# A change to a kernel

A Trainium2 kernel in Tile. Each change is traced through the code before it is run; then its result is given, and at the end why.

## The inputs

From the reference program:

~~~python
D_MODEL = 1024
BATCH = 1
SEQ = 1024
DEPTH = 1
GRID_W = 64
CTX_LEN = 256
MIX_WIDTH = D_MODEL
POOL_WIDTH = MIX_WIDTH // 2
N_POOL_GROUPS = 4
POOL_GROUP_DIM = POOL_WIDTH // N_POOL_GROUPS
POOL_WINDOWS = (2, 4, 8, 16)
ATTN_WIDTH = MIX_WIDTH - POOL_WIDTH
N_HEADS = 8
HEAD_DIM = ATTN_WIDTH // N_HEADS
NA_KH = 8
NA_KW = 16
NA_QB = 16
NA_KB = 32
NA_NCB = GRID_W // NA_QB
D_FF = 4 * D_MODEL
N_MOD = 6
EPS = 1e-6
kernel_name = 'hybrid_pool_natten_dit_block'
_drawn_inputs = setup_inputs
def setup_inputs(seed: int = 0) -> dict:
    key = jax.random.key(seed)
    ks = jax.random.split(key, 17)
    D = D_MODEL
    nrm = jax.random.normal
    return {
        'x': nrm(ks[0], (BATCH, SEQ, D), jnp.float32),
        'c': nrm(ks[1], (BATCH, D), jnp.float32),
        'ctx': nrm(ks[2], (BATCH, CTX_LEN, D), jnp.float32),
        'c_ctx': nrm(ks[3], (D,), jnp.float32),
        'w_mod': nrm(ks[4], (DEPTH, D, N_MOD * D), jnp.float32) * (0.5 * D ** -0.5),
        'b_mod': nrm(ks[5], (DEPTH, N_MOD * D), jnp.float32) * 0.02,
        'g_pre_mix': 1.0 + 0.1 * nrm(ks[6], (DEPTH, D), jnp.float32),
        'g_post_mix': 1.0 + 0.1 * nrm(ks[7], (DEPTH, D), jnp.float32),
        'g_pre_mlp': 1.0 + 0.1 * nrm(ks[8], (DEPTH, D), jnp.float32),
        'g_post_mlp': 1.0 + 0.1 * nrm(ks[9], (DEPTH, D), jnp.float32),
        'w_in': nrm(ks[10], (DEPTH, D, POOL_WIDTH + 3 * ATTN_WIDTH), jnp.float32) * D ** -0.5,
        'pool_w': nrm(ks[11], (DEPTH, N_POOL_GROUPS, POOL_GROUP_DIM, POOL_GROUP_DIM), jnp.float32) * POOL_GROUP_DIM ** -0.5,
        'pool_scale': 1.0 + 0.1 * nrm(ks[12], (DEPTH, POOL_WIDTH), jnp.float32),
        'rpb': 0.1 * nrm(ks[13], (DEPTH, N_HEADS, 2 * NA_KH - 1, 2 * NA_KW - 1), jnp.float32),
        'w_out': nrm(ks[14], (DEPTH, MIX_WIDTH, D), jnp.float32) * MIX_WIDTH ** -0.5,
        'w_mlp_in': nrm(ks[15], (DEPTH, D, D_FF), jnp.float32) * D ** -0.5,
        'w_mlp_out': nrm(ks[16], (DEPTH, D_FF, D), jnp.float32) * D_FF ** -0.5,
    }
def setup_inputs(seed=0):
    import zlib
    import numpy as np
    out = dict(_drawn_inputs(seed))
    spreads = {}
    factors = {'rpb': 8.0}
    for name, (base, spread) in spreads.items():
        noise = np.random.default_rng([zlib.crc32(name.encode()), seed]).standard_normal(out[name].shape)
        drawn = base * np.exp(spread * noise) if base else spread * noise
        out[name] = __import__('jax').numpy.asarray(drawn.astype(out[name].dtype))
    for name, factor in factors.items():
        out[name] = (out[name] * factor).astype(out[name].dtype)
    return out
~~~

## The kernel

This version passes the check below. Parts that the changes do not touch are left out, as marked.

~~~python
from contextlib import ExitStack, contextmanager
import numpy as np
import concourse.bass as bass
import concourse.tile as tile
from concourse import mybir
from concourse.masks import make_identity
from concourse._compat import with_exitstack
F32 = mybir.dt.float32
F32R = mybir.dt.float32r
AF = mybir.ActivationFunctionType
ALU = mybir.AluOpType
PSUM = bass.MemoryType.PSUM
DRAM = bass.MemoryType.DRAM
P = 128
D = 1024
KT = D // P
SEQ = 1024
NT = SEQ // P
CTX = 256
GW = 64
NH = 8
HD = 64
KH, KW = 8, 16
ROWS = SEQ // GW
DFF = 4096
EPS = 1e-6
WINDOWS = (2, 4, 8, 16)
BIG = 3.0e38
QR, QC = 16, 8
NM = GW // QC
NLOC = 3 * P
NKEY = NLOC + CTX
TR, TC = 31, 31
ULEN = QR * TC - 7
def _mask_table():
    m = np.zeros((P, 2, 3, QR, QC), np.float32)
    kr, kc = np.arange(QR)[:, None], np.arange(QC)[None, :]
    for q in range(P):
        r, c = QR - 1 - q // QC, QC - 1 - q % QC
        rs = min(max(r - KH // 2, 0), ROWS - KH)
        for i in range(3):
            rel = QC * (i - 1) + kc - c
            row = (kr >= rs) & (kr < rs + KH) & (kc >= 0)
            m[q, 0, i] = np.where(row, 0.0, BIG)
            m[q, 1, i] = np.where(row & (rel >= -(KW // 2)) & (rel < KW // 2), 0.0, BIG)
    return m.reshape(P, 2 * NLOC)
def _edge_table():
    e = np.zeros((len(WINDOWS), 16), np.float32)
    for g, w in enumerate(WINDOWS):
        lo, hi = w // 2, w - 1 - w // 2
        for i in range(lo):
            e[g, i] = 1.0 / (i + hi + 1)
        for i in range(hi):
            t = SEQ - hi + i
            e[g, 8 + i] = 1.0 / (SEQ - (t - lo))
    return e.reshape(1, -1)
def _pick_table():
    e = np.zeros((P, 4), np.float32)
    for w in range(2):
        for v in range(2):
            e[32 * w + v, 2 * w + v] = e[64 + 32 * w + v, 2 * w + v] = 1.0
    return e
@with_exitstack
def hybrid_block(ctx, tc, x, ctx_in, w_mod, b_mod, gp1, gp2, w_in, pool_w, rpb, w_out, w1, w2, vectors,
# ... lines 65 to 67 left out
    const = ctx.enter_context(tc.tile_pool(name="const", bufs=1))
    wraw = ctx.enter_context(tc.tile_pool(name="wraw", bufs=4))
    whl = ctx.enter_context(tc.tile_pool(name="whl", bufs=8))
    act = ctx.enter_context(tc.tile_pool(name="act", bufs=33))
    small = ctx.enter_context(tc.tile_pool(name="small", bufs=1))
    dram = ctx.enter_context(tc.tile_pool(name="dram", bufs=1, space=DRAM))
    def cst(name, shape, dt=F32):
        return const.tile(shape, dt, tag=name, name=name)
    def sm(name, n, bufs=1):
        return small.tile([P, n], F32, tag=name.split("_")[0], name=name, bufs=bufs)
    def page(name, dt=F32):
        return act.tile([P, 1024], dt, tag="pg", name=name)
    @contextmanager
    def in_order(*engines):
        block = nc.cur_bb
        n = len(block.bb.instructions)
        last = {}
        yield last
        assert nc.cur_bb is block
        for i in block.bb.instructions[n:]:
            if i.engine in engines:
                if i.engine in last:
                    tc.add_manual_dep(i, last[i.engine].name,
                                      mybir.DependencyInfo(mybir.DependencyClass.NoSync, mybir.DependencyReason.DATA),
                                      reason="order")
                last[i.engine] = i
    tiles = lambda a: a.rearrange("(r m c) d -> m r c d", r=QR, m=NM)
    xg, og = tiles(x), tiles(out)
    ident = cst("ident", [P, P])
    make_identity(nc, ident)
    ones = cst("ones", [P, P])
    nc.vector.memset(ones, 1.0)
    nhalf = cst("nhalf", [P, 1])
    nc.vector.memset(nhalf, -0.5)
    def mean_square(junk, src, ms):
        nc.scalar.activation(junk, src, AF.Square, scale=D ** -0.5, accum_out=ms)
    def rsqrt_of(name, ms, more=None):
        v = sm(f"v{name}", 1, 4)
        if more is None:
            nc.vector.tensor_scalar_add(v, ms, EPS)
        else:
            nc.vector.scalar_tensor_tensor(v, ms, EPS, more, add, add)
        r = sm(f"r{name}", 1, 4)
        nc.gpsimd.tensor_tensor(r, v, nhalf, ALU.pow)
        return r
    def split(src, hi, lo):
        nc.scalar.copy(hi, src)
        nc.vector.tensor_tensor(lo, src, hi.bitcast(F32), sub)
    def load(name, src):
        raw = wraw.tile([P, 1024], F32, tag="raw", name=f"{name}w")
        nc.sync.dma_start(raw.rearrange("p (a b) -> p a b", b=src.shape[-1]), src)
        return raw
    def high_low(name, raw):
        hi = whl.tile([P, 1024], F32R, tag="hl", name=f"{name}h")
        lo = whl.tile([P, 1024], F32R, tag="hl", name=f"{name}l")
        split(raw, hi, lo)
        return hi, lo
    def weights(name, src):
        return high_low(name, load(name, src))
    def pair(w, kk, c0, n):
        return w[2 * kk * P : (2 * kk + 2) * P, c0 : c0 + n].rearrange("(a p) f -> p a f", p=P)
    def wk(w, k, lo, c, n):
        return w[k // 2][lo][:, (k % 2) * 512 + c : (k % 2) * 512 + c + n]
    def three(ps, ahi, alo, bhi, blo, first, last, more=False):
        nc.tensor.matmul(ps, ahi, bhi, start=first, stop=False, skip_group_check=more)
        nc.tensor.matmul(ps, ahi, blo, start=False, stop=False, skip_group_check=more)
        nc.tensor.matmul(ps, alo, bhi, start=False, stop=last, skip_group_check=more)
    def modulated(tmp, name, src, scale, shift, hi, lo, n, on_act=False):
        h = tmp.tile([P, 512], F32, tag="t", name=f"{name}t")
        if on_act:
            nc.scalar.activation(h[:, :n], src, AF.Identity, bias=shift, scale=scale)
            nc.scalar.copy(hi, h[:, :n])
        else:
            nc.scalar.activation(hi, src, AF.Identity, bias=shift, scale=scale)
            nc.vector.tensor_scalar(h[:, :n], src, scale, shift, mul, add)
        nc.vector.tensor_tensor(lo, h[:, :n], hi.bitcast(F32), sub)
    def mod_sum(name, c, alloc, sT):
        acc = alloc(f"acc{name}")
        nc.gpsimd.memset(acc, 0.0)
        nc.gpsimd.dma_start(acc[0:1, :], b_mod[c * D : (c + 1) * D].rearrange("(o d) -> o d", o=1))
        yield acc
        for k in range(KT):
            w = load(f"wm{name}_{k}", w_mod[k * P : (k + 1) * P, c * D : (c + 1) * D])
            nc.vector.scalar_tensor_tensor(acc, w, sT[:, k : k + 1], acc, mul, add)
            yield acc
    def mod_gate(name, acc, gp, bank):
        g = load(f"gp{name}", gp.rearrange("(o d) -> o d", o=1).to_broadcast([P, D]).rearrange("p (a b) -> p a b", a=2))
        for h in range(2):
            hs = slice(h * 512, (h + 1) * 512)
            ps = bank(f"pg{name}{h}")
            nc.tensor.matmul(ps, ones, acc[:, hs], start=True, stop=True)
            nc.vector.tensor_tensor(acc[:, hs], ps, g[:, hs], mul)
    def mod_column(name, acc, bank):
        ps = bank(f"pc{name}")
        for k in range(KT):
            nc.tensor.matmul(ps[:, k : k + 1], acc[:, k * P : (k + 1) * P], ones[:, 0:1], start=True, stop=True)
        return ps[:, :KT]
    gates = {}
    def gate_page(name):
        g = page(f"G{name}")
        nc.sync.dma_start(g, gates[name].to_broadcast([P, D]))
        return g
    sx = cst("sx", [P, KT])
    a2, s2 = cst("a2", [P, KT]), cst("s2", [P, KT])
    with tc.tile_pool(name="ps1", bufs=8, space=PSUM) as ps1, tc.tile_pool(name="tmp1", bufs=3) as tmp:
        def bank(name):
            return ps1.tile([P, 512], F32, tag="mm", name=name)
        def once(name, shape):
            return tmp.tile(shape, F32, tag=name, name=name, bufs=1)
        ET = mybir.EngineType
# ... lines 178 to 183 left out
        def token_tile(name, src):
            t = page(name)
            nc.sync.dma_start(t, src)
            return t
        def mod_load(q, kh, w):
            src = w_mod[:, w * D + q * 256 : w * D + (q + 1) * 256].rearrange("(h k p) f -> h p k f", p=P, h=2)
            t = page(f"wm{q}_{kh}_{w}")
            nc.sync.dma_start(t.rearrange("p (k f) -> p k f", k=4), src[kh])
            return t
        xn = [token_tile(f"x{n}", x[n * P : (n + 1) * P, :]) for n in range(NT)]
        wm, raw_k = [], []
        for q in range(4):
            raw_k.append(load(f"wk{q}", pair(w_in, q, 1024, 512)))
            wm.append([[mod_load(q, kh, w) for w in range(2)] for kh in range(2)])
        cp = [token_tile(f"c{i}", ctx_in[i * P : (i + 1) * P, :]) for i in range(2)]
        nc.vector.tensor_scalar_add(b_sc, b_sc, 1.0)
# ... lines 200 to 209 left out
        def squares(name, t):
            jk = page(f"jk{name}")
            ms = sm(f"ms_{name}", 1, 4)
            mean_square(jk, t, ms)
            inverse[name] = rsqrt_of(f"t_{name}", ms)
        def normalised(name, t):
            nc.vector.tensor_scalar_mul(t, t, inverse[name])
        xT = [None] * KT
        def turned(pts, n):
            for k in range(KT):
                nc.tensor.transpose(pts[k][:, (n % 4) * P : (n % 4 + 1) * P], xn[n][:, k * P : (k + 1) * P], ident)
        def by_bands(pts, h):
            for k in range(KT):
                if xT[k] is None:
                    xT[k] = page(f"xT{k}")
                to = xT[k].rearrange("p (m r c) -> p m r c", m=NM, r=QR)[:, :, 8 * h : 8 * h + 8]
                (nc.vector.tensor_copy if k % 2 else nc.scalar.copy)(
                    to, pts[k].rearrange("p (r m c) -> p m r c", m=NM, c=QC))
        for h in range(2):
            pts = [bank(f"pxt{h}_{k}") for k in range(KT)]
            if h == 0:
                squares("x0", xn[0])
            for n in range(4 * h, 4 * h + 4):
# ... lines 233 to 235 left out
                normalised(f"x{n}", xn[n])
                turned(pts, n)
            if h == 0:
                squares("x5", xn[5])
# ... lines 240 to 242 left out
        def mod_rows(q):
            pm = bank(f"pm{q}")[:, :256]
            for k in range(KT):
                for w in range(2):
                    c = 2 * (k % 2) + w
                    o = (k % 4) * 256
                    nc.tensor.matmul(pm[32 * c : 32 * c + 32, :], sT[:, k, :], wm[q][k // 4][w][:, o : o + 256],
                                     start=(k < 2), stop=(k >= KT - 2))
            mr = tmp.tile([P, 256], F32, tag="mrow", name=f"mrow{q}", bufs=2)
            nc.scalar.copy(mr, pm)
            return mr
        def shift_scale(q, mr):
            pt = bank(f"pmt{q}")
            for j in range(2):
                nc.tensor.matmul(pt[:, 4 * j : 4 * j + 4], mr[:, j * P : (j + 1) * P], pck, start=True, stop=True)
            pv = pt[:, :8].rearrange("p (j w v) -> p w v j", w=2, v=2)
            hs = slice(2 * q, 2 * q + 2)
            for v in range(2):
                nc.vector.tensor_tensor(a1[v][:, hs], pv[:, 1, v], b_sc[:, hs], add)
                nc.vector.tensor_tensor(a1[v][:, hs], a1[v][:, hs], g1c[:, hs], mul)
                nc.vector.tensor_tensor(s1[v][:, hs], pv[:, 0, v], b_sh[:, hs], add)
        hx = [[None] * KT for _ in range(2)]
        def latent(b, k):
            src = xT[k][:, b * 512 : (b + 1) * 512]
            h = page(f"hx{b}_{k}", F32R)
            modulated(tmp, f"hx{b}_{k}", src, a1[0][:, k : k + 1], s1[0][:, k : k + 1], h[:, :512], h[:, 512:], 512,
                      on_act=(b == 1))
            hx[b][k] = h
        def feature_group(ps, w, c, b, ks):
            for k in ks:
                h = hx[b][k]
                three(ps, wk(w, k, 0, c, P), wk(w, k, 1, c, P), h[:, :512], h[:, 512:], k == 0, k == KT - 1)
        wgt = []
        kT = [None] * 4
        pks = [[bank(f"pk{j}_{b}") for j in range(4 if b == 0 else 2)] for b in range(2)]
        def some_keys(b, js, k):
            for j in js:
                feature_group(pks[b][j], wgt, j * P, b, (k,))
        def kept_keys(b, j):
            if kT[j] is None:
                kT[j] = page(f"kT{j}")
            nc.scalar.copy(kT[j][:, b * 512 : (b + 1) * 512], pks[b][j])
        def latents(q):
            for b in range(2):
                for k in (2 * q, 2 * q + 1):
                    latent(b, k)
        wgt.append(high_low("wk0", raw_k[0]))
        shift_scale(0, mod_rows(0))
        latents(0)
        for q in range(4):
            some_keys(0, range(4), 2 * q)
            if q < 3:
                mr = mod_rows(q + 1)
                wgt.append(high_low(f"wk{q + 1}", raw_k[q + 1]))
            some_keys(0, range(4), 2 * q + 1)
            if q < 3:
# ... lines 299 to 313 left out
        for k in range(KT):
            for i in range(2):
                o = (k % 2) * 256 + i * P
                nc.tensor.transpose(pct[k // 2][:, o : o + P], cp[i][:, k * P : (k + 1) * P], ident)
        hc = []
        for k in range(KT):
# ... lines 320 to 322 left out
            modulated(tmp, f"hc{k}", pct[k // 2][:, (k % 2) * 256 : (k % 2) * 256 + 256], a1[1][:, k : k + 1],
                      s1[1][:, k : k + 1], hp[:, o : o + 256], hp[:, o + 256 : o + 512], 256,
                      on_act=True)
            hc.append((hp[:, o : o + 256], hp[:, o + 256 : o + 512]))
        for k in range(5, KT):
            some_keys(1, (2, 3), k)
# ... lines 329 to 331 left out
        def background(n=1):
            for _ in range(n):
                while rest:
                    try:
                        next(rest[0])
                        break
                    except StopIteration:
                        rest.pop(0)
        def mod_row(name, c, gp):
            for acc in mod_sum(name, c, page, sx):
                yield
            mod_gate(name, acc, gp, bank)
            gates[name] = dram.tile([1, D], F32, tag=f"g{name}", name=f"g{name}")
            nc.sync.dma_start(gates[name], acc[0:1, :])
        def mod_features(name, c, use):
            for acc in mod_sum(name, c, page, sx):
                yield
            use(mod_column(name, acc, bank))
        rest.append(mod_features("sh", 3, lambda p: nc.vector.tensor_copy(s2, p)))
        rest.append(mod_features("sc", 4, lambda p: nc.vector.scalar_tensor_tensor(a2, p, 1.0, g2c, add, mul)))
        rest.append(mod_row("a", 2, gp1))
        rest.append(mod_row("b", 5, gp2))
        def in_group(name, c0):
            return [weights(f"{name}{kk}", pair(w_in, kk, c0, 512)) for kk in range(KT // 2)]
        def token_group(ps, w, hk):
            for k in range(KT):
                hi, lo = hk(k)
                three(ps, hi, lo, wk(w, k, 0, 0, 512), wk(w, k, 1, 0, 512), k == 0, k == KT - 1)
# ... lines 360 to 364 left out
        for i in range(2):
            ps = bank(f"pkc{i}")
            token_group(ps, wgt, ctx_tok(i))
            if i:
                wgt = [high_low(f"wv{kk}", raw_v[kk]) for kk in range(KT // 2)]
            nc.scalar.copy(kct[:, i], ps)
        startup.close()
        with tc.issue_after(last[ET.DVE]):
            background(4)
        vcp = page("vc")
        for i in range(2):
            ps = bank(f"pvc{i}")
            token_group(ps, wgt, ctx_tok(i))
            nc.scalar.copy(vcp[:, i * 512 : (i + 1) * 512], ps)
            background()
            pt = bank(f"pkct{i}")
            for j in range(4):
                nc.tensor.transpose(pt[:, j * P : (j + 1) * P], kct[:, i, j * P : (j + 1) * P], ident)
            nc.scalar.copy(kcp.rearrange("p (j i t) -> p i j t", j=4, i=2)[:, i],
                               pt.rearrange("p (j t) -> p j t", j=4))
        kc = kcp.rearrange("p (j t) -> p j t", j=4)
        vp = [page(f"v{i}") for i in range(4)]
        for m in range(NM):
            ps = bank(f"pv{m}")
            token_group(ps, wgt, lat_tok(m // 4, m % 4))
            nc.scalar.copy(vp[m // 2][:, (m % 2) * 512 : (m % 2) * 512 + 512], ps)
            background(3)
        vb = [vp[m // 2][:, (m % 2) * 512 : (m % 2) * 512 + 512] for m in range(NM)]
        wgt = in_group("wu", 0)
        pwt = once("pwt", [P, 4, P])
# ... lines 395 to 398 left out
        def pooled(g):
            up, w = yT[g], WINDOWS[g]
            lo, hi = w // 2, w - 1 - w // 2
            bufs = [page(f"sa{g}"), page(f"sb{g}")]
            cur, span, i = up, 1, 0
            while span < w:
                nxt = bufs[i % 2]
                i += 1
                n = SEQ - 2 * span + 1
                nc.vector.tensor_tensor(nxt[:, :n], cur[:, :n], cur[:, span : span + n], add)
                cur, span = nxt, 2 * span
            ed = tmp.tile([P, 16], F32, tag="ed", name=f"ed{g}", bufs=2)
            nc.vector.reduce_sum(ed[:, 0:1], up[:, 0 : hi + 1], axis=mybir.AxisListType.X)
            for q in range(1, lo):
                nc.vector.tensor_tensor(ed[:, q : q + 1], ed[:, q - 1 : q], up[:, hi + q : hi + q + 1], add)
            if hi:
                nc.vector.reduce_sum(ed[:, 7 + hi : 8 + hi], up[:, SEQ - 1 - lo : SEQ], axis=mybir.AxisListType.X)
            for q in range(hi - 2, -1, -1):
                t = SEQ - hi + q
                nc.vector.tensor_tensor(ed[:, 8 + q : 9 + q], ed[:, 9 + q : 10 + q], up[:, t - lo : t - lo + 1], add)
            dp = bufs[i % 2]
            nc.vector.scalar_tensor_tensor(dp[:, lo : SEQ - hi], cur[:, : SEQ - w + 1], 1.0 / w,
                                           up[:, lo : SEQ - hi], mul, sub)
            nc.vector.tensor_tensor(ed[:, :lo], ed[:, :lo], edg[:, g, :lo], mul)
            nc.vector.tensor_tensor(dp[:, :lo], ed[:, :lo], up[:, :lo], sub)
            if hi:
                nc.vector.tensor_tensor(ed[:, 8 : 8 + hi], ed[:, 8 : 8 + hi], edg[:, g, 8 : 8 + hi], mul)
                nc.vector.tensor_tensor(dp[:, SEQ - hi :], ed[:, 8 : 8 + hi], up[:, SEQ - hi :], sub)
            return dp
        def pool_out(g, dp):
            dv = dp.rearrange("p (r m c) -> p m r c", r=QR, m=NM)
            for b in range(2):
                ps = bank(f"py{g}_{b}")
                nc.tensor.matmul(ps, pwt[:, g, :], dv[:, 4 * b : 4 * b + 4], start=True, stop=True)
                nc.scalar.activation(yT[g][:, b * 512 : (b + 1) * 512], ps, AF.Identity, scale=pscol[:, g : g + 1])
        for g in range(4):
            up = page(f"u{g}")
            for b in range(2):
                ps = bank(f"pu{g}_{b}")
                feature_group(ps, wgt, g * P, b, range(KT))
                nc.scalar.copy(up.rearrange("p (r m c) -> p m r c", r=QR, m=NM)[:, 4 * b : 4 * b + 4],
                                   ps.rearrange("p (m r c) -> p m r c", m=4, r=QR))
            yT.append(up)
            dT.append(pooled(g))
            if g:
                pool_out(g - 1, dT[g - 1])
        tabs, msk = [], []
        def mask_page():
            mskp = page("msk")[:, : 2 * NLOC]
            nc.sync.dma_start(mskp, mask)
            msk.append(mskp.rearrange("p (a i r c) -> p a i r c", a=2, i=3, r=QR))
            for i in range(2):
                tabs.append([page(f"tab{i}{e}") for e in range(2)])
                for t in tabs[i]:
                    nc.gpsimd.memset(t[:, NLOC:NKEY], 0.0)
        def tables(j):
            u = page(f"U{j}").rearrange("p (e t) -> p e t", e=2)
            for e in range(2):
                base = rpb.offset + (2 * j + e) * TR * TC
                nc.sync.dma_start(u[:, e, :ULEN], bass.AP(tensor=rpb.tensor, offset=base,
                                                                 ap=[[TC, QR], [1, QC], [1, ULEN]]))
            for e in range(2):
                uv = u[:, e, : QR * TC].rearrange("p (r c) -> p r c", c=TC)
                t = tabs[j % 2][e]
                for a, o in ((1, 0), (0, NKEY)):
                    for i in range(3):
                        nc.gpsimd.tensor_tensor(
                            t[:, o + i * P : o + (i + 1) * P].rearrange("p (r c) -> p r c", c=QC),
                            msk[0][:, a, i], uv[:, :, i * QC : (i + 1) * QC], sub)
        wgt = in_group("wq", 512)
        qT = [[None] * 2 for _ in range(4)]
        qp = {}
        def queries(j, b, ps, n):
            feature_group(ps, wgt, j * P, b, range(KT))
            if j % 2 == 0:
                qp[b] = page(f"q{b}_{j}")
            qT[j][b] = qp[b][:, (j % 2) * 512 : (j % 2) * 512 + 512]
            background(n)
            nc.scalar.activation(qT[j][b].rearrange("p (m t) -> p m t", t=P)[:, :, ::-1],
                                 ps.rearrange("p (m t) -> p m t", t=P), AF.Identity, scale=-(HD ** -0.5))
        for j in range(4):
            queries(j, 0, bank(f"pq{j}_0"), 2 if j > 1 else 0)
            if j == 2:
                pool_out(3, dT[3])
        for j in range(2):
            if j == 0:
                mask_page()
                tables(0)
            queries(j, 1, bank(f"pq{j}_1"), 3)
    mix = [[None] * 8 for _ in range(2)]
    with (
        tc.tile_pool(name="ps_s", bufs=2, space=PSUM) as ps_s,
        tc.tile_pool(name="ps_t", bufs=3, space=PSUM) as ps_t,
        tc.tile_pool(name="ps_o", bufs=1, space=PSUM) as ps_o,
        tc.tile_pool(name="att", bufs=1) as att,
    ):
        def bank(name):
            return ps_t.tile([P, 512], F32, tag="T", name=name)
        units = [(j, m) for j in range(4) for m in range(NM)]
        probs, least, sums, turns, turned, outs = {}, {}, {}, {}, {}, {}
        def scores(i):
            j, m = units[i]
            inner = 0 < m < NM - 1
            n = NKEY if inner else 4 * P
            o = 1 if m == 0 else 0
            q = qT[j][m // 4]
            cols = slice((m % 4) * P, (m % 4 + 1) * P)
            heads = [slice(e * HD, (e + 1) * HD) for e in range(2)]
            S = [ps_s.tile([P, 1024], F32, tag="S", name=f"S{j}_{m}_{e}") for e in range(2)]
            if inner:
                parts = ((128, kT[j][:, (m - 1) * P : (m + 2) * P]), (512, kc[:, j, :]))
            else:
                parts = ((0, kc[:, j, :]), (256, kT[j][:, (m + o - 1) * P : (m + o + 1) * P]))
            for c0, keys in parts:
                for e, hs in enumerate(heads):
                    nc.tensor.matmul(S[e][:, c0 : c0 + keys.shape[1]], q[hs, cols], keys[hs], start=True, stop=True)
            halves = lambda a: a.rearrange("p (a b) -> p a b", a=2)
            for e in range(2):
                t = tabs[j % 2][e]
                sp = att.tile([P, NKEY], F32, tag="sp", name=f"sp{j}_{m}_{e}", bufs=6)[:, :n]
                if inner:
                    s, bt, to = S[e][:, 128:768], t[:, :NKEY], sp
                else:
                    s, to = halves(S[e][:, 0:512]), halves(sp)
                    if o:
                        bt = halves(t[:, 2 * P : 8 * P])[:, :, P:]
                    else:
                        bt = halves(t[:, NLOC : NLOC + 512])
                nm = sm(f"nm_{i}_{e}", 1, 6)
                nc.vector.tensor_tensor_reduce(out=to, in0=s, in1=bt, scale=1.0, scalar=BIG, op0=add, op1=ALU.min,
                                               accum_out=nm)
                probs[i, e] = sp
                least[i, e] = nm
        def exps(i, e):
            if e == 0:
                sums[i] = sm(f"su_{i}", 2, 4)
            sp = probs[i, e]
            nc.scalar.activation(sp, sp, AF.Exp, bias=least[i, e], scale=-1.0, accum_out=sums[i][:, e : e + 1])
        def shares(i):
            ri = sm(f"ri_{i}", 2, 4)
            nc.vector.reciprocal(ri, sums[i])
            for e in range(2):
                nc.vector.tensor_scalar_mul(probs[i, e], probs[i, e], ri[:, e : e + 1])
        def turn(i, e):
            j, m = units[i]
            if e < 2:
                if e == 0:
                    turns[i] = [page(f"pt{i}").rearrange("p (e i t) -> p e i t", e=2, i=4), None]
                t = bank(f"T{i}_{e}")
                for c in range(4):
                    nc.tensor.transpose(t[:, c * P : (c + 1) * P], probs[i, e][:, c * P : (c + 1) * P], ident)
                turned[e] = t
            elif 0 < m < NM - 1:
                t = bank(f"T{i}_x")
                for e in range(2):
                    nc.tensor.transpose(t[:, e * P : (e + 1) * P], probs[i, e][:, 4 * P : 5 * P], ident)
                turned[2] = t
        def turn_kept(i, e):
            if e < 2:
                nc.scalar.copy(turns[i][0][:, e], turned.pop(e).rearrange("p (i t) -> p i t", i=4))
            elif 2 in turned:
                px = page(f"px{i}")[:, : 2 * P].rearrange("p (e t) -> p e t", e=2)
                nc.scalar.copy(px, turned.pop(2)[:, : 2 * P].rearrange("p (e t) -> p e t", e=2))
                turns[i][1] = px
        def values(i):
            j, m = units[i]
            b = m // 4
            if m % 4 == 0:
                outs[j, b] = ps_o.tile([P, 512], F32, tag="po", name=f"po{j}_{b}")
            po = outs[j, b]
            vc = [vcp[:, 0:512], vcp[:, 512:1024]]
            if 0 < m < NM - 1:
                vs = vb[m - 1 : m + 2] + vc
            else:
                o = 1 if m == 0 else 0
                vs = vc + vb[m + o - 1 : m + o + 1]
            pt, px = turns[i]
            for c, v in enumerate(vs):
                for e in range(2):
                    f = (2 * j + e) * HD
                    nc.tensor.matmul(po[e * HD : (e + 1) * HD, (m % 4) * P : (m % 4 + 1) * P], v[:, f : f + HD],
                                     pt[:, e, c] if c < 4 else px[:, e], start=(c == 0), stop=(c == len(vs) - 1))
            if m % 4 == 3:
                mp = page(f"mix{b}_{4 + j}", F32R)
                hi, lo = (mp[:, o : o + 512].rearrange("p (m t) -> p m t", t=P) for o in (0, 512))
                pv = po.rearrange("p (m t) -> p m t", t=P)[:, :, ::-1]
                nc.scalar.copy(hi, pv)
                nc.vector.tensor_tensor(lo, pv, hi.bitcast(F32), sub)
                mix[b][4 + j] = mp
        N = len(units)
        SPLITS = (7, 8, 9, 15, 16, 17, 23, 24)
        kks = (2, 3, 0, 1)
        raw_o, wo = {}, {}
        def pool_split(n):
            b, g = n // 4, n % 4
            mp = page(f"mix{b}_{g}", F32R)
            split(yT[g][:, b * 512 : (b + 1) * 512], mp[:, :512], mp[:, 512:])
            mix[b][g] = mp
        with in_order(ET.PE, ET.Activation, ET.DVE, ET.SP):
            for i in range(N + 3):
                if i < N and units[i][1] == 2 and units[i][0] < 3:
                    tables(units[i][0] + 1)
                if i < N:
                    scores(i)
                if 1 < i <= N + 1:
                    for e in range(3):
                        turn(i - 2, e)
                    for e in range(2):
                        turn_kept(i - 2, e)
                if i < N:
                    exps(i, 0)
                if 1 < i <= N + 1:
                    turn_kept(i - 2, 2)
                full = i > 2 and units[i - 3][1] % 4 == 3
                if i < N and not full:
                    exps(i, 1)
                if i < 2:
                    queries(2 + i, 1, bank(f"pq{2 + i}_1"), 3 if i == 0 else 99)
                if 0 < i <= N:
                    shares(i - 1)
                if i > 2:
                    values(i - 3)
                if i < N and full:
                    exps(i, 1)
                if i in SPLITS:
                    pool_split(SPLITS.index(i))
                if i == 20:
                    for kk in kks:
                        raw_o[0, kk] = load(f"wo0_{kk}", pair(w_out, kk, 0, 512))
                if i >= N:
                    wo[kks[i - N]] = high_low(f"wo0_{kks[i - N]}", raw_o[0, kks[i - N]])
    with tc.tile_pool(name="ps2", bufs=8, space=PSUM) as ps2:
      def bank(name):
          return ps2.tile([P, 512], F32, tag="mm", name=name)
      with ExitStack() as tmp2:
        tmp = tmp2.enter_context(tc.tile_pool(name="tmp2", bufs=4))
        wo[kks[3]] = high_low(f"wo0_{kks[3]}", raw_o[0, kks[3]])
        for kk in kks:
            raw_o[1, kk] = load(f"wo1_{kk}", pair(w_out, kk, 512, 512))
        G1 = gate_page("a")
        order = (4, 5, 6, 0, 1, 2, 3, 7)
        ssm = [sm(f"ssm{h}", NT) for h in range(2)]
        mp1 = [page(f"mp1_{t}") for t in range(NT)]
        def out_group(h):
            w = wo if h == 0 else {kk: high_low(f"wo1_{kk}", raw_o[1, kk]) for kk in kks}
            hs = slice(h * 512, (h + 1) * 512)
            for t in range(NT):
                b, i = t // 4, t % 4
                ps = bank(f"pw{h}_{t}")
                for n, k in enumerate(order):
                    mp = mix[b][k]
                    three(ps, mp[:, i * P : (i + 1) * P], mp[:, 512 + i * P : 512 + (i + 1) * P],
                          wk(w, k, 0, 0, 512), wk(w, k, 1, 0, 512), n == 0, n == 7)
                jk = tmp.tile([P, 512], F32, tag="t", name=f"jo{h}_{t}")
                mean_square(jk, ps, ssm[h][:, t : t + 1])
                nc.vector.tensor_tensor(mp1[t][:, hs], ps, G1[:, hs], mul)
                yield t
        for _ in out_group(0):
            pass
        x1d = [dram.tile([P, D], F32, tag=f"x1_{t}", name=f"x1_{t}") for t in range(NT)]
        tok = {}
        plain = {}
        def normal_pair(b, kp, both=True):
            f = page(f"nf{b}_{kp}")
            for o in range(2):
                k = 2 * kp + o
                pt = bank(f"px{b}_{k}")
                for i in range(4):
                    nc.tensor.transpose(pt[:, i * P : (i + 1) * P], mp1[4 * b + i][:, k * P : (k + 1) * P], ident)
                fo = f[:, o * 512 : (o + 1) * 512]
                if b and o and both:
                    nc.vector.tensor_scalar(fo, pt, a2[:, k : k + 1], s2[:, k : k + 1], mul, add)
                else:
                    nc.scalar.activation(fo, pt, AF.Identity, bias=s2[:, k : k + 1], scale=a2[:, k : k + 1])
            return f
        def token_part(name, kp, f):
            hi, lo = page(f"th{name}_{kp}", F32R), page(f"tl{name}_{kp}", F32R)
            split(f, hi, lo)
            tok[name, kp] = hi, lo
        def first_half():
            for kp in (0, 1, 2, 3):
                plain[0, kp] = normal_pair(0, kp)
                token_part("B11" if kp < 2 else "B21", kp % 2, plain[0, kp])
        held = {}
        def second_half(names):
            if not held:
                nf = dict((kp, normal_pair(1, kp, kp % 2 == 0)) for kp in (0, 2, 1, 3))
                nf = [nf[kp] for kp in range(4)]
                held["b12"], held["B22"] = nf[:2], nf[2:]
                held["T1"], held["T2"] = [[page(f"t{i}_{kp}") for kp in range(2)] for i in (1, 2)]
            b12, b22, b21 = held["b12"], held["B22"], [plain[0, 2 + kp] for kp in range(2)]
            for name in names:
                for kp in range(2):
                    t1, t2 = held["T1"][kp], held["T2"][kp]
                    src = {"T1": t1, "T2": t2, "T3": b12[kp], "B22": b22[kp], "T4": b21[kp]}[name]
                    if name == "T2":
                        nc.vector.tensor_tensor(t1, b12[kp], plain[0, kp], sub)
                        nc.vector.tensor_tensor(t2, b22[kp], t1, sub)
                    elif name == "T3":
                        nc.vector.tensor_tensor(src, b22[kp], src, sub)
                    elif name == "T4":
                        nc.vector.tensor_tensor(src, src, t2, sub)
                    token_part(name, kp, src)
# ... lines 702 to 712 left out
        NF = DFF // P
        NPAIR = NF // 2
        EARLY = 6
        hidd = {n: [dram.tile([P, 1024], F32, tag=f"hd{n}_{g}", name=f"hd{n}_{g}") for g in range(NPAIR // 2)]
                for n in ("A11", "A12", "A22", "S1", "S2", "S3", "S4")}
        NG = NPAIR // 2
        blocks = lambda v: v.rearrange("p (a f) -> p a f", a=4)
        def weight_parts(p, which):
            if which == ("A11", "A12"):
                r = load(f"wa{p}", w1[:, p * 256 : p * 256 + P].rearrange("(a p) f -> p a f", p=P))
                a = {(0, kh): blocks(r[:, kh * 512 : (kh + 1) * 512]) for kh in range(2)}
            else:
                raw = [blocks(load(f"wa{p}_{kh}", w1[kh * 512 : (kh + 1) * 512, p * 256 : (p + 1) * 256]
                                   .rearrange("(a p) f -> p a f", p=P))) for kh in range(2)]
                a = {(i, kh): raw[kh][:, :, i * P : (i + 1) * P] for i in range(2) for kh in range(2)}
            made = {}
            def combined(n, x, y, op):
                made[n] = blocks(tmp.tile([P, 512], F32, tag="t", name=f"{n}_{p}"))
                nc.vector.tensor_tensor(made[n], x, y, op)
            for n in which:
                if n == "S2":
                    combined("S1", a[1, 0], a[1, 1], add)
                    combined("S2", made["S1"], a[0, 0], sub)
                elif n == "S3":
                    combined("S3", a[0, 0], a[1, 0], sub)
                elif n == "S4":
                    combined("S4", a[0, 1], made["S2"], sub)
                k = {"A11": (0, 0), "A12": (0, 1), "A22": (1, 1)}.get(n)
                src = a[k] if k else made[n]
                w = whl.tile([P, 1024], F32R, tag="hl", name=f"wp{n}_{p}")
                split(src, blocks(w[:, :512]), blocks(w[:, 512:]))
                yield w
        def product(ps, w, name, begin):
            for k in range(4):
                hi, lo = (t[:, (k % 2) * 512 : (k % 2) * 512 + 512] for t in tok[name, k // 2])
                three(ps, w[:, k * P : (k + 1) * P], w[:, 512 + k * P : 512 + (k + 1) * P], hi, lo,
                      begin and k == 0, k == 3, more=not begin)
        def part(name):
            return tmp.tile([P, 512], F32, tag="z", name=name, bufs=7)
        def squared(src, r):
            nc.scalar.activation(r, src, AF.Relu)
            nc.scalar.activation(r, r, AF.Square)
        def kept(name, p):
            return hidd[name][p // 2][:, (p % 2) * 512 : (p % 2) * 512 + 512]
        later, fixed = [], []
        def flush():
            now, later[:] = later[:], []
            for f in now:
                f()
        def defer(f, *args):
            if fixed:
                later.append(lambda: f(*args))
            else:
                f(*args)
        def keep(name, p, src):
            nc.scalar.dma_start(kept(name, p), src)
        def lookahead(gens, n):
            ahead = []
            for g in gens:
                for w in g:
                    ahead.append(w)
                    if len(ahead) > n:
                        yield ahead.pop(0)
            yield from ahead
        def early_sequence():
            for p in range(0, EARLY, 2):
                both = [weight_parts(q, ("A11", "A12")) for q in (p, p + 1) if q < EARLY]
                for _ in range(2):
                    for g in both:
                        yield next(g)
        def sequence():
            for p in range(NPAIR):
                yield from weight_parts(p, ("S2", "S1", "S3", "S4", "A22") if p < EARLY else
                                        ("A11", "S2", "S1", "S3", "A12", "S4", "A22"))
        parts = lookahead([early_sequence()], 4)
        def step(ps, name, begin):
            product(ps, next(parts), name, begin)
            flush()
        def first_sum(p):
            x = bank(f"phx{p}")
            step(x, "B11", True)
            if p in (EARLY - 2, EARLY - 1):
                o = (p - EARLY + 2) * 512
                s1 = two_sums[:, o : o + 512]
            else:
                s1 = part(f"s1_{p}")
            nc.scalar.copy(s1, x)
            return x, s1
        def second_sum(p, x):
            step(x, "B21", False)
            r11 = part(f"r11_{p}")
            squared(x, r11)
            defer(keep, "A11", p, r11)
            return r11
        def combine_hidden(p, r11, r21, r22, sa, sb):
            nc.vector.tensor_tensor(sa[:, :512], r21, r22, add)
            nc.vector.tensor_tensor(sb[:, :512], r11, r21, sub)
            nc.vector.tensor_tensor(sa[:, 512:], sa[:, :512], r11, sub)
            defer(keep, "S1", p, sa[:, :512])
            defer(keep, "S3", p, sb[:, :512])
            defer(keep, "S2", p, sa[:, 512:])
        def combine_last(p, r12, sa, sb):
            nc.vector.tensor_tensor(sb[:, 512:], r12, sa[:, 512:], sub)
            defer(keep, "S4", p, sb[:, 512:])
        def block_pair(p, ahead):
            sa, sb = page(f"sa{p}"), page(f"sb{p}")
            if p < EARLY:
                s1, r11 = early[p], sb[:, 512:]
                nc.sync.dma_start(r11, kept("A11", p))
            else:
                x, s1 = first_sum(p)
            y = bank(f"phy{p}")
# ... lines 825 to 829 left out
            c22 = part(f"c22_{p}")
            nc.scalar.copy(c22, z)
            v = bank(f"phv{p}")
            step(v, "T3", True)
# ... lines 834 to 854 left out
        def columns(raw, i, h, g):
            nc.sync.dma_start(raw.rearrange("p (a f) -> p a f", a=2), w2v[i][:, 2 * g : 2 * g + 2, h * 512 : (h + 1) * 512])
            return raw
        def wcols(name, i, h, g):
            return columns(wraw.tile([P, 1024], F32, tag="raw", name=f"{name}_{g}"), i, h, g)
        def split_pages(name, raw):
            hi, lo = page(f"{name}h", F32R), page(f"{name}l", F32R)
            split(raw, hi, lo)
            return hi, lo
        def hidden(name, g, early=False):
            if early:
                r = wraw.tile([P, 1024], F32, tag="raw", name=f"hr{name}_{g}")
            else:
                r = tmp.tile([P, 1024], F32, tag="h", name=f"hr{name}_{g}", bufs=4)
            nc.sync.dma_start(r, hidd[name][g])
            return split_pages(f"hh{name}_{g}", r)
        def operands(name, g, made=None):
            made = made or high_low
            if name == "P1":
# ... lines 874 to 894 left out
        AHEAD = 3
# ... lines 896 to 902 left out
        def prepare():
            i = coming.pop(0) if coming else None
            if i:
                made[i] = operands(*i, split_pages if i in (("P4", NG - 2), ("P4", NG - 1)) else None)
        early = {}
        two_sums = page("s1")
        with in_order(ET.PE) as first:
            for p in range(0, EARLY, 2):
                both = [q for q in (p, p + 1) if q < EARLY]
# ... lines 912 to 916 left out
                if p == 0:
                    with in_order(ET.Activation, ET.DVE) as made_first:
                        second_half(("T2",))
                else:
                    second_half(("T1", "T3") if p == 2 else ("B22", "T4"))
            parts = lookahead([sequence()], 4)
            with tc.issue_after(made_first[ET.Activation]), tc.issue_after(made_first[ET.DVE]):
                block_pair(0, lambda: None)
            for p in range(1, NPAIR - 1):
                block_pair(p, lambda: None)
        fixed.append(True)
        with tc.issue_after(first[ET.PE]), in_order(ET.PE, ET.Activation, ET.DVE, ET.SP):
            block_pair(NPAIR - 1, prepare)
# ... lines 930 to 933 left out
            tmp = tmp2.enter_context(tc.tile_pool(name="tmp3", bufs=4))
            def four(name):
                return [bank(f"{name}_{t}") for t in range(4)]
            def halves(name):
                both = [page(f"{name}{i}") for i in range(2)]
                return [both[t // 2][:, (t % 2) * 512 : (t % 2) * 512 + 512] for t in range(4)]
            def token_sums(ps, t, groups, first, last, more):
                n = 2 * len(groups)
                for j in range(n):
                    a, w = groups[j // 2]
                    o = (j % 2) * 512
                    three(ps[t], a[0][:, o + t * P : o + (t + 1) * P], a[1][:, o + t * P : o + (t + 1) * P],
                          w[0][:, o : o + 512], w[1][:, o : o + 512], first and j == 0, last and j == n - 1, more=more)
            def group(ps, name, g, more=False):
                prepare()
                for t in range(4):
                    token_sums(ps, t, [made.pop((name, g)) if t == 3 else made[name, g]], g == 0 and not more,
                               g == NG - 1, more)
            sq = [sm(f"sy{h}", NT) for h in range(2)]
            rows = {}
            def half(m, h):
                return rows[m][:, h * 512 : (h + 1) * 512]
            def gated(m, h, src):
                jk = tmp.tile([P, 512], F32, tag="t", name=f"jy{h}_{m}", bufs=3)
                mean_square(jk, src, sq[h][:, m : m + 1])
                nc.vector.tensor_tensor(half(m, h), src, G2[:, h * 512 : (h + 1) * 512], mul)
            ending = []
            def end():
                for m, rs, xt, cuts in ending:
                    for c in range(cuts):
                        cs = slice(c * D // cuts, (c + 1) * D // cuts)
                        nc.vector.scalar_tensor_tensor(xt[:, cs], rows[m][:, cs], rs, xt[:, cs], mul, add)
                        nc.sync.dma_start(og[m][:, :, cs], xt[:, cs])
                ending.clear()
            def finish(m, h, src, xt, cuts):
                c = tmp.tile([P, 512], F32, tag="t", name=f"c{m}", bufs=3)
                nc.vector.tensor_tensor(c, src, u2[m % 4], add)
                end()
                gated(m, h, c)
                ending.append((m, rsqrt_of(f"y_{m}", sq[0][:, m : m + 1], sq[1][:, m : m + 1]), xt, cuts))
            x = four("pyx")
            for g in range(NG):
# ... lines 976 to 979 left out
            for t in range(4):
                nc.scalar.copy(s1[t], x[t])
            y = four("pyy")
            for g in range(NG):
# ... lines 984 to 1001 left out
            for t in range(4):
                nc.scalar.copy(s5[t], z[t])
            for g in range(NG // 2):
                group(v, "P4", g, more=True)
# ... lines 1006 to 1014 left out
            for m in range(4):
                xts[m] = wraw.tile([P, 1024], F32, tag="raw", name=f"xo{m}")
# ... lines 1017 to 1027 left out
_OUT = ((1, SEQ, D), "float32")
def kernel(x, c, ctx, c_ctx, w_mod, b_mod, g_pre_mix, g_post_mix, g_pre_mlp, g_post_mlp,
           w_in, pool_w, pool_scale, rpb, w_out, w_mlp_in, w_mlp_out):
    import concourse.bacc as bacc
    from concourse.bass_utils import run_bass_kernel_spmd
    arr = lambda a: np.ascontiguousarray(np.asarray(a))
# ... lines 1034 to 1044 left out
    args = [nc.dram_tensor(f"in_{n}", a.shape, mybir.dt.from_np(a.dtype), kind="ExternalInput").ap()
            for n, a in ins.items()]
    args.append(nc.dram_tensor("out_0", (SEQ, D), F32, kind="ExternalOutput").ap())
    with tile.TileContext(nc) as tc:
        hybrid_block(tc, *args)
    r = run_bass_kernel_spmd(nc, [{f"in_{n}": a for n, a in ins.items()}], core_ids=[0])
    return r.results[0]["out_0"].reshape(1, SEQ, D)
~~~

## The check

Each version is built for the chip and then run in the instruction-level simulator with its race detector on. The run must end, and the outputs must be finite and agree with the reference within bounds. A version can fail by a data race, a semaphore race, a deadlock, NaN or inf, wrong values, a read of memory that it has not written, or a refusal by the build. The simulator fills memory that was never written with NaN and refuses most reads of bytes that still belong to an earlier tile. Tile gives a tile its slot at its first write; tiles of one tag take their slots in the order in which the code first writes them, while other ready work may be reordered; a deadlock over slots is found when the kernel is built.

## Change 1, to the kernel above

~~~diff
--- before.py
+++ after.py
@@ -539,26 +539,32 @@
             nc.vector.reciprocal(ri, sums[i])
             for e in range(2):
                 nc.vector.tensor_scalar_mul(probs[i, e], probs[i, e], ri[:, e : e + 1])
-        def turn(i, e):
-            j, m = units[i]
-            if e < 2:
-                if e == 0:
-                    turns[i] = [page(f"pt{i}").rearrange("p (e i t) -> p e i t", e=2, i=4), None]
-                t = bank(f"T{i}_{e}")
-                for c in range(4):
-                    nc.tensor.transpose(t[:, c * P : (c + 1) * P], probs[i, e][:, c * P : (c + 1) * P], ident)
-                turned[e] = t
-            elif 0 < m < NM - 1:
-                t = bank(f"T{i}_x")
-                for e in range(2):
-                    nc.tensor.transpose(t[:, e * P : (e + 1) * P], probs[i, e][:, 4 * P : 5 * P], ident)
-                turned[2] = t
-        def turn_kept(i, e):
-            if e < 2:
-                nc.scalar.copy(turns[i][0][:, e], turned.pop(e).rearrange("p (i t) -> p i t", i=4))
-            elif 2 in turned:
+        def turn(i):
+            m = units[i][1]
+            inner = 0 < m < NM - 1
+            main = [(c, e) for c in range(4) for e in range(2)]
+            extra = [(4, e) for e in range(2)] if inner else []
+            t = [bank(f"T{i}_{h}") for h in range(2)]
+            tx = bank(f"T{i}_x") if inner else None
+            order = (extra + main, main + extra)
+            for n in range(len(main + extra)):
+                for h in range(2):
+                    c, e = order[h][n]
+                    hs = slice(h * HD, (h + 1) * HD)
+                    o = (2 * e + h) * HD if c == 4 else (4 * e + c) * HD
+                    nc.tensor.transpose((tx if c == 4 else t[h])[:, o : o + HD],
+                                        probs[i, e][hs, c * P : (c + 1) * P], ident[hs, hs])
+            turned[i] = t, tx
+        def turn_kept(i, h):
+            t, tx = turned[i]
+            if h == 0:
+                turns[i] = [page(f"pt{i}").rearrange("p (e i t) -> p e i t", e=2, i=4), None]
+            if h < 2:
+                nc.scalar.copy(turns[i][0].rearrange("p e i t -> p (e i) t")[:, :, h * HD : (h + 1) * HD],
+                               t[h].rearrange("p (a t) -> p a t", a=8))
+            elif tx is not None:
                 px = page(f"px{i}")[:, : 2 * P].rearrange("p (e t) -> p e t", e=2)
-                nc.scalar.copy(px, turned.pop(2)[:, : 2 * P].rearrange("p (e t) -> p e t", e=2))
+                nc.scalar.copy(px, tx[:, : 2 * P].rearrange("p (e t) -> p e t", e=2))
                 turns[i][1] = px
         def values(i):
             j, m = units[i]
@@ -601,14 +607,12 @@
                 if i < N:
                     scores(i)
                 if 1 < i <= N + 1:
-                    for e in range(3):
-                        turn(i - 2, e)
-                    for e in range(2):
-                        turn_kept(i - 2, e)
+                    turn(i - 2)
                 if i < N:
                     exps(i, 0)
                 if 1 < i <= N + 1:
-                    turn_kept(i - 2, 2)
+                    for h in range(3):
+                        turn_kept(i - 2, h)
                 full = i > 2 and units[i - 3][1] % 4 == 3
                 if i < N and not full:
                     exps(i, 1)
~~~

### Trace

1. The diff, hunk by hunk.
- Hunk 1, `turn`: now takes only `i`. Each 128×128 transpose becomes two transposes over 64 query partitions, `probs[i, e][hs, c*P:(c+1)*P]` with `ident[hs, hs]`, and output [128, 64]. PSUM tiles of pool `ps_t`, tag "T", `bufs=3`: `t[0]` and `t[1]` per half `h`, and `tx` for inner units. The issue order alternates h and follows `order`.
- Hunk 1, `turn_kept`: the `pt{i}` page (tag "pg") is now created here at `h == 0`. ScalarE copies `t[h]` into columns `h*64..h*64+63` of each of 8 blocks, and `tx[:, :256]` into `px`. `turned` is keyed by `i` and not popped.
- Hunk 2, loop: one `turn(i - 2)` call. All three `turn_kept` calls now come after `exps(i, 0)`.

2. Are the new operands legal? The input `probs[i, e][hs, ...]` is SBUF, [64, 128], starting at partition 0 or 64. `ident[hs, hs]` is [64, 64], starts at the same partition and is the diagonal block, so it is an identity. The Trainium skill ("TensorE: Matmul & The Clock Gate") states that the row tile position comes from where the operands start in SBUF, at 0/32/64/96, and the column position from the output's start. Here h=0 is row position 0, h=1 is row position 64, and every output starts at partition 0 and covers 128 partitions in fp32. The operands are legal, and the two halves are two different row tiles.

3. Do the main blocks land where `values` reads them? For `c < 4`, `o = (4*e + c)*64` runs 0..448, so `t[h]` is filled over 0..511 by eight transposes. `t[h].rearrange("p (a t) -> p a t", a=8)` gives a = 4e + c with t = 64. The destination `"p e i t -> p (e i) t"` gives (e i) = 4e + i, and the slice `h*HD:(h+1)*HD` picks query columns 0..63 or 64..127. So `pt[:, e, c][k, 64h + t] = probs[i, e][64h + t, 128c + k]`, the full transpose once both h=0 and h=1 copies are done. `values(i - 3)` runs one trip later, after both copies. The layout agrees.

4. Does the fifth block agree? `o = (2*e + h)*64` gives 0 (e0,h0), 64 (e0,h1), 128 (e1,h0), 192 (e1,h1). All of `tx[:, :256]` is written, and `"p (e t) -> p e t", e=2` reads column 128e + 64h + t as `px[:, e]` at query 64h + t. Inner units have `n = NKEY = 640`, so columns 512..639 of `probs` exist. No unwritten byte is read.

5. Edge units, m = 0 or 7 (unit 0 at trip i=2, unit 31 at trip i=33). `extra = []`, `tx = None`, both orders equal `main`, and there are 8 trips of n with 16 transposes. h=0 writes only `t[0]` and h=1 writes only `t[1]`. Each row tile has its own tile and so its own bank. `turn_kept(·, 2)` does nothing, and `values` uses c = 0..3 only. These units are clean.

6. Inner unit, unit 1 at trip i=3, by hand, with n = 0..9:
- n=0: h0 (4,0) → tx 0; h1 (0,0) → t[1] 0.
- n=1: h0 (4,1) → tx 128; h1 (0,1) → t[1] 256.
- n=2: h0 (0,0) → t[0] 0; h1 (1,0) → t[1] 64.
- n=3..7: h0 → t[0]; h1 → t[1].
- n=8: h0 (3,0) → t[0] 192; h1 (4,0) → tx 64.
- n=9: h0 (3,1) → t[0] 448; h1 (4,1) → tx 192.

`tx` is [128, 512] fp32, one 2 KiB bank. It is written by row tile 0 at issue positions 1 and 3, and by row tile 64 at positions 18 and 20, on all four quadrants. Units 2..6, 9..14, 17..22 and 25..30 repeat this.

7. Does anything order those two sets of writes? Fourteen transposes lie between position 3 and position 18. The Trainium skill ("PSUM — Partial Sum Buffer") states that different row tiles may not access one bank at the same time and that software must synchronise them. It also states that two TensorE writes from different row tiles of one tiling mode into one bank × quadrant raise the collision error, or give silently wrong sums. The TensorE page gives that matmuls start and end in program order, but different row groups run concurrently, a few ns apart. In-order start and end does not make position 3 complete before position 18 starts. Fourteen instructions of spacing is a distance, not a wait.

The code adds only `in_order`, whose edges are `DependencyClass.NoSync`: queue order with no semaphore. The four writes address disjoint columns (0, 128 against 64, 192), so no write-after-write on bytes links them. Tile gives two TensorE instructions on one bank queue order only, and expects each row tile to have its own PSUM tile. No intervening transpose waits on a completion of position 1 or 3. A slot wait for `t[0]` at position 5 waits on a ScalarE copy of an earlier tile, which does not depend on this unit's `tx` writes. Nothing closes the suspicion: two row tiles write the `tx` bank unsynchronised.

8. Is there a slot deadlock on tag "T" with 3 slots? The first writes for an inner unit come in the order tx, t[1], t[0], which needs all three slots. The previous unit's tiles are released by its `turn_kept` copies one trip earlier. Those wait only on that unit's transposes and on `exps(i, 0)`, which needs `scores(i)`, issued on PE before `turn`. `queries` takes "T" banks at i=0 and 1. Their ScalarE readers belong to trips 0 and 1, before the first `turn` at i=2. No cycle forms.

9. Slot reuse across units. A bank last written by one row tile and next by the other passes through the ScalarE copy and its release, which is a cross-engine wait. `scores` writes `S[0]` and `S[1]` from separate row tiles into separate tiles, unchanged.

10. The moved ScalarE copies. The queue per trip is now `exps(i, 0)`, three copies, `exps(i, 1)`. The copies read `t[h]` and `tx` after their last transposes through Tile's cross-engine waits. `probs` has 6 "sp" slots for units i, i-1 and i-2, and is still freed by `turn(i - 2)`. `scores(i)` needs unit i-3's slots, freed one trip earlier. The page count for "pg" is unchanged, one `pt` per unit and one `px` per inner unit. Bits in PSUM: each column is written once per tile by a transpose and nothing accumulates.

11. Weighing. The values, coverage and slots hold, and the operands are legal. The one open fault is the shared `tx` bank, written from row tiles 0 and 64 with queue order only, in each of 24 inner units, first at unit 1. The staggered `order` makes an overlap in time unlikely, and a detector that allows for such distance would let the version pass. The code, however, holds no wait between those writes. The forecast is a PSUM bank conflict reported as a data race, with a pass as the second possibility.

Verdict before the run: it fails with a data race (chance of passing: 40 in 100).

### Result

The version failed with a data race.

~~~text
PsumBankConflict: PSUM bank conflict (core 0): PE WRITE(T1_x_2037) and the earlier PE WRITE(T1_x_2037) both use PSUM bank 6, partitions 0-31, and nothing orders them: the earlier instruction is PE instruction #1087 and engine PE is only synchronized with PE instructions through #1080. PSUM collision: two Tensor Engine matmuls from different row tiles (stationary operands at SBUF partitions 0 and 64, tiling mode 64x128) write the same PSUM bank quadrant (partitions 0-127 and 0-127) without ordering. The PE array runs different row tiles of one tiling mode concurrently; on trn2 this is NRT error 1004 (PSUM_COLLISION) at 4 or more fp32 columns per matmul and silently wrong sums at 1-2 columns.
Prior Instruction I-2040 :  PE Matmult wait:S[DVE_49]>=212 out=[dt.float32@T1_x_2037_set+128:[[512, 128], [1, 64]]] in=[dt.float32@ident_72_set:[[128, 64], [1, 64]], dt.float32@sp0_1_1_1932_set+512:[[640, 64], [1, 128]]] start_tensor_calc=True stop_tensor_calc=True is_transpose=True tile_size=(64, 128) tile_position=(0, 0) 
Current Instruction I-2055 :  PE Matmult out=[dt.float32@T1_x_2037_set+64:[[512, 128], [1, 64]]] in=[dt.float32@ident_72_set+8256:[[128, 64], [1, 64]], dt.float32@sp0_1_0_1929_set+41472:[[640, 64], [1, 128]]] start_tensor_calc=True stop_tensor_calc=True is_transpose=True tile_size=(64, 128) tile_position=(64, 0) 
~~~

## Trying a fix

Steps 6 and 7 found this fault. `T1_x_2037` is unit 1's `tx`: I-2040 writes column 128 from tile position (0, 0), I-2055 writes column 64 from (64, 0), and PE is synchronized only through #1080, before #1087. The `tx` bank needs one row tile; all 8 banks are allotted, so transpose the fifth block whole.

~~~diff
--- before.py
+++ after.py
@@ -544,15 +544,14 @@
             inner = 0 < m < NM - 1
             main = [(c, e) for c in range(4) for e in range(2)]
-            extra = [(4, e) for e in range(2)] if inner else []
             t = [bank(f"T{i}_{h}") for h in range(2)]
             tx = bank(f"T{i}_x") if inner else None
-            order = (extra + main, main + extra)
-            for n in range(len(main + extra)):
+            for c, e in main:
                 for h in range(2):
-                    c, e = order[h][n]
                     hs = slice(h * HD, (h + 1) * HD)
-                    o = (2 * e + h) * HD if c == 4 else (4 * e + c) * HD
-                    nc.tensor.transpose((tx if c == 4 else t[h])[:, o : o + HD],
-                                        probs[i, e][hs, c * P : (c + 1) * P], ident[hs, hs])
+                    o = (4 * e + c) * HD
+                    nc.tensor.transpose(t[h][:, o : o + HD], probs[i, e][hs, c * P : (c + 1) * P], ident[hs, hs])
+            if inner:
+                for e in range(2):
+                    nc.tensor.transpose(tx[:, e * P : (e + 1) * P], probs[i, e][:, 4 * P : 5 * P], ident)
             turned[i] = t, tx
         def turn_kept(i, h):
~~~

Each `t[h]` is written from one row tile, and `tx` only by two transposes over all 128 partitions, so no bank of a unit has two row tiles. Columns 128e..128e+127 of `tx` match the `px` copy. Three tag "T" tiles still fit three slots, first written as t[0], t[1], tx and copied in that order. The remaining risk is slot reuse between half and full row tiles, but the ScalarE copy and its release order that. Chance of passing: 90 in 100.

The patched version passed the check.

The run confirms that the patched version passes the check, though it was not run on a chip. The patch cures the fault: `tx` now has one row tile. It gives up the split of the fifth block in the 24 inner units; the eight main blocks stay split. "The `tx` bank needs one row tile" is too strong: a completion wait before the h=1 writes to `tx` would also serve.

## Why change 1 failed

The rule that decides the case is on the skill page "PSUM — Partial Sum Buffer": different row tiles may not access one bank at once, and software must synchronise them.

The original `turn` transposed all 128 partitions at once, so its transposes used no separate row tiles, and queue order was enough.

On a chip an overlap gives error 1004 at 64 columns. Whether writes 14 transposes apart overlap was not run.

The trace in hindsight. The forecast was right, and steps 6 and 7 decided it.

Step 8 has a false clause, that those copies "wait only on that unit's transposes and on `exps(i, 0)`". `in_order` also puts them behind all earlier ScalarE work; on the trip after a full one, that includes the full trip's `mix` copy in `values` and its late `exps(i, 1)`. No cycle follows from that.

Step 10's queue, `exps(i, 0)`, three copies, `exps(i, 1)`, does not hold on every trip: an edge unit has two copies, trips 0 and 1 have none, and on a full trip `exps(i, 1)` comes after `values`. The result does not turn on that.

Step 11's doubt, that the detector might allow for distance, is settled: 14 transposes did not count as ordering.

To carry over. When a change splits a matmul or transpose into operands starting at different SBUF partitions (0 and 64), list which PSUM tile each row tile writes. A bank × quadrant shared by two row tiles of one tiling mode needs a completion wait or an explicit drain between them, and disjoint columns, queue order or spacing do not supply one.
